# A change to a kernel

A Trainium2 kernel in raw Bass for eight cores. Each change is traced through the code before it is run; then its result is given, and at the end why.

## The reference

~~~python
import jax, jax.numpy as jnp
from jax import lax
D_MODEL = 2048
BATCH = 4
SEQ = 2048
DEPTH = 2
DEC_BATCH = 128
DEC_SEQ = 1
D_MIX_A = D_MODEL // 2
A_HEADS = 8
A_HEAD_DIM = D_MIX_A // A_HEADS
CHUNK = 128
D_MIX_B = D_MODEL // 2
POOL_WINDOWS = (2, 4, 8, 16)
POOL_GROUPS = 4
POOL_GROUP_DIM = D_MIX_B // POOL_GROUPS
POOL_BUF = 15
D_MIX_C = D_MODEL // 2
CONV_WIDTH = 31
CONV_BUF = CONV_WIDTH - 1
N_BRANCH = 3
N_IN = 2 * D_MIX_A + D_MIX_B + 2 * D_MIX_C + N_BRANCH * D_MODEL
D_FF = ((8 * D_MODEL // 3 + 255) // 256) * 256
LN_EPS = 1e-5
def layer_norm(x, g, b):
    xf = x.astype(jnp.float32)
    mu = jnp.mean(xf, axis=-1, keepdims=True)
    xc = xf - mu
    var = jnp.mean(xc * xc, axis=-1, keepdims=True)
    y = xc * lax.rsqrt(var + LN_EPS) * g.astype(jnp.float32) + b.astype(jnp.float32)
    return y.astype(x.dtype)
def chunk_spatial_mix(v, ws, bs):
    b, t, c = v.shape
    n_chunks = -(-t // CHUNK)
    pad = n_chunks * CHUNK - t
    vp = jnp.pad(v, ((0, 0), (0, pad), (0, 0))).reshape(b, n_chunks, CHUNK, A_HEADS, A_HEAD_DIM)
    causal = jnp.tril(jnp.ones((CHUNK, CHUNK), dtype=bool))
    wm = jnp.where(causal[None], ws, 0).astype(v.dtype)
    s = jnp.einsum('hij,bcjhd->bcihd', wm, vp) + jnp.transpose(bs)[None, None, :, :, None]
    return s.reshape(b, n_chunks * CHUNK, c)[:, :t]
def multiscale_pool(xb, prefix, w_group, scale):
    b, t, _ = xb.shape
    p_len = prefix.shape[1]
    ext = jnp.concatenate([prefix, xb], axis=1)
    extf = ext.astype(jnp.float32)
    cs = jnp.pad(jnp.cumsum(extf, axis=1), ((0, 0), (1, 0), (0, 0)))
    pos = jnp.arange(p_len, p_len + t)
    parts = []
    for g, w in enumerate(POOL_WINDOWS):
        lo = jnp.maximum(pos - w + 1, 0)
        cnt = (pos - lo + 1).astype(jnp.float32)
        sl = slice(g * POOL_GROUP_DIM, (g + 1) * POOL_GROUP_DIM)
        win = cs[:, pos + 1, sl] - cs[:, lo, sl]
        parts.append(win / cnt[None, :, None])
    pooled = (jnp.concatenate(parts, axis=-1) - extf[:, p_len:]).astype(xb.dtype)
    pg = pooled.reshape(b, t, POOL_GROUPS, POOL_GROUP_DIM)
    mixed = jnp.einsum('btgc,gcd->btgd', pg, w_group).reshape(b, t, D_MIX_B)
    return mixed * scale, ext[:, -POOL_BUF:]
def causal_depthwise_conv(c, prefix, w_dw, b_dw):
    ext = jnp.concatenate([prefix, c], axis=1)
    out = lax.conv_general_dilated(
        ext, w_dw[:, None, :].astype(ext.dtype), window_strides=(1,), padding='VALID',
        dimension_numbers=('NWC', 'WIO', 'NWC'), feature_group_count=D_MIX_C)
    return out + b_dw, ext[:, -CONV_BUF:]
def decoder_layer(x, pool_prefix, conv_prefix, alpha,
                  w_in, b_in, a_ln_g, a_ln_b, a_ws, a_bs, w_a_out,
                  b_w_group, b_scale, w_b_out,
                  c_w_dw, c_b_dw, c_ln_g, c_ln_b, w_c_out,
                  w_out, ln1_g, ln1_b, w_ffn_up, w_ffn_down, ln2_g, ln2_b):
    h = jnp.einsum('btd,dn->btn', x, w_in) + b_in
    s1 = 2 * D_MIX_A
    s2 = s1 + D_MIX_B
    s3 = s2 + 2 * D_MIX_C
    h_a, h_b, h_c, h_g = h[..., :s1], h[..., s1:s2], h[..., s2:s3], h[..., s3:]
    u, v = jnp.split(jax.nn.gelu(h_a, approximate=False), 2, axis=-1)
    v = layer_norm(v, a_ln_g, a_ln_b)
    y_a = jnp.einsum('btc,cd->btd', u * chunk_spatial_mix(v, a_ws, a_bs), w_a_out)
    pooled, pool_rows = multiscale_pool(h_b, pool_prefix, b_w_group, b_scale)
    y_b = jnp.einsum('btc,cd->btd', pooled, w_b_out)
    c_val, c_gate = jnp.split(h_c, 2, axis=-1)
    conv, conv_rows = causal_depthwise_conv(c_val * jax.nn.sigmoid(c_gate), conv_prefix, c_w_dw, c_b_dw)
    y_c = jnp.einsum('btc,cd->btd', jax.nn.silu(layer_norm(conv, c_ln_g, c_ln_b)), w_c_out)
    gates = jax.nn.sigmoid(h_g).reshape(h_g.shape[:-1] + (N_BRANCH, D_MODEL))
    merged = gates[..., 0, :] * y_a + gates[..., 1, :] * y_b + gates[..., 2, :] * y_c
    mix = jnp.einsum('btc,cd->btd', merged, w_out)
    x = layer_norm(alpha * x + mix, ln1_g, ln1_b)
    f_gate, f_up = jnp.split(jnp.einsum('btd,df->btf', x, w_ffn_up), 2, axis=-1)
    ffn = jnp.einsum('btf,fd->btd', jax.nn.silu(f_gate) * f_up, w_ffn_down)
    x = layer_norm(alpha * x + ffn, ln2_g, ln2_b)
    return x, pool_rows, conv_rows, v
def setup_inputs(seed: int = 0) -> dict:
    key = jax.random.key(seed)
    ks = jax.random.split(key, 26)
    beta = (8.0 * DEPTH) ** -0.25
    def nrm(k, shape, scale):
        return jax.random.normal(k, shape, jnp.float32) * scale
    def gain(k, shape):
        return 1.0 + nrm(k, shape, 0.02)
    L = DEPTH
    return {
        "x_prompt": nrm(ks[0], (BATCH, SEQ, D_MODEL), 1.0),
        "x_sample": nrm(ks[1], (DEC_BATCH, DEC_SEQ, D_MODEL), 1.0),
        "state_pool": nrm(ks[2], (L, DEC_BATCH, POOL_BUF, D_MIX_B), 1.0),
        "state_conv": nrm(ks[3], (L, DEC_BATCH, CONV_BUF, D_MIX_C), 1.0),
        "w_in": nrm(ks[4], (L, D_MODEL, N_IN), D_MODEL ** -0.5),
        "b_in": nrm(ks[5], (L, N_IN), 0.02),
        "a_ln_g": gain(ks[6], (L, D_MIX_A)),
        "a_ln_b": nrm(ks[7], (L, D_MIX_A), 0.02),
        "a_ws": nrm(ks[8], (L, A_HEADS, CHUNK, CHUNK), 0.5 * CHUNK ** -0.5),
        "a_bs": 1.0 + nrm(ks[9], (L, A_HEADS, CHUNK), 0.1),
        "w_a_out": nrm(ks[10], (L, D_MIX_A, D_MODEL), beta * D_MIX_A ** -0.5),
        "b_w_group": nrm(ks[11], (L, POOL_GROUPS, POOL_GROUP_DIM, POOL_GROUP_DIM), POOL_GROUP_DIM ** -0.5),
        "b_scale": 1.0 + nrm(ks[12], (L, D_MIX_B), 0.1),
        "w_b_out": nrm(ks[13], (L, D_MIX_B, D_MODEL), beta * D_MIX_B ** -0.5),
        "c_w_dw": nrm(ks[14], (L, CONV_WIDTH, D_MIX_C), CONV_WIDTH ** -0.5),
        "c_b_dw": nrm(ks[15], (L, D_MIX_C), 0.02),
        "c_ln_g": gain(ks[16], (L, D_MIX_C)),
        "c_ln_b": nrm(ks[17], (L, D_MIX_C), 0.02),
        "w_c_out": nrm(ks[18], (L, D_MIX_C, D_MODEL), beta * D_MIX_C ** -0.5),
        "w_out": nrm(ks[19], (L, D_MODEL, D_MODEL), beta * D_MODEL ** -0.5),
        "ln1_g": gain(ks[20], (L, D_MODEL)),
        "ln1_b": nrm(ks[21], (L, D_MODEL), 0.02),
        "w_ffn_up": nrm(ks[22], (L, D_MODEL, 2 * D_FF), D_MODEL ** -0.5),
        "w_ffn_down": nrm(ks[23], (L, D_FF, D_MODEL), beta * D_FF ** -0.5),
        "ln2_g": gain(ks[24], (L, D_MODEL)),
        "ln2_b": nrm(ks[25], (L, D_MODEL), 0.02),
    }
def reference(x_prompt, x_sample, state_pool, state_conv,
              w_in, b_in, a_ln_g, a_ln_b, a_ws, a_bs, w_a_out,
              b_w_group, b_scale, w_b_out,
              c_w_dw, c_b_dw, c_ln_g, c_ln_b, w_c_out,
              w_out, ln1_g, ln1_b, w_ffn_up, w_ffn_down, ln2_g, ln2_b):
    alpha = (2.0 * DEPTH) ** 0.25
    n_prompt = x_prompt.shape[0]
    yp = x_prompt
    ys = x_sample
    pool_p, conv_p, pool_s, conv_s, v_s = [], [], [], [], []
    for l in range(DEPTH):
        lw = (w_in[l], b_in[l], a_ln_g[l], a_ln_b[l], a_ws[l], a_bs[l], w_a_out[l],
              b_w_group[l], b_scale[l], w_b_out[l],
              c_w_dw[l], c_b_dw[l], c_ln_g[l], c_ln_b[l], w_c_out[l],
              w_out[l], ln1_g[l], ln1_b[l], w_ffn_up[l], w_ffn_down[l], ln2_g[l], ln2_b[l])
        pool0 = jnp.zeros((n_prompt, 0, D_MIX_B), yp.dtype)
        conv0 = jnp.zeros((n_prompt, CONV_BUF, D_MIX_C), yp.dtype)
        yp, pr, cr, _ = decoder_layer(yp, pool0, conv0, alpha, *lw)
        ys, ps, cs, vs = decoder_layer(ys, state_pool[l].astype(ys.dtype), state_conv[l].astype(ys.dtype), alpha, *lw)
        pool_p.append(pr)
        conv_p.append(cr)
        pool_s.append(ps)
        conv_s.append(cs)
        v_s.append(vs)
    new_pool_prompt = jnp.stack(pool_p, axis=0)
    new_conv_prompt = jnp.stack(conv_p, axis=0)
    new_pool_sample = jnp.stack(pool_s, axis=0)
    new_conv_sample = jnp.stack(conv_s, axis=0)
    new_chunk_v_sample = jnp.stack(v_s, axis=0)
    return (yp, ys, new_pool_prompt, new_conv_prompt, new_pool_sample, new_conv_sample, new_chunk_v_sample)
~~~

## The kernel

This version passes the check below. Parts that the changes do not touch are left out, as marked.

~~~python
import numpy as np
from contextlib import ExitStack
import concourse.bass as bass
import concourse.mybir as mybir
from concourse.bass_utils import run_bass_kernel_spmd
F32 = mybir.dt.float32
BF16 = mybir.dt.bfloat16
AF = mybir.ActivationFunctionType
ALU = mybir.AluOpType
AX = mybir.AxisListType
D = 2048
NIN = 11264
DFF = 5632
DEPTH = 2
# ... lines 15 to 26 left out
PV_WDW = 120
# ... lines 28 to 30 left out
        self.sem = stack.enter_context(nc.semaphore(name))
        self.name = name
        self.n = 0
        self.after = {}
        self.known = known
    def up(self, *key, by=1):
        self.n += by
        assert key not in self.after, (self.name, key)
        self.after[key] = self.n
        return by
    def at(self, *key):
        if self.known is None:
            return 1
        return self.known["sig", self.name][key]
# ... lines 45 to 48 left out
    def wait_ge(self, sig, value):
        if self.seen.get(sig.name, 0) < value:
            self.seen[sig.name] = value
            self.engine.wait_ge(sig.sem, value)
# ... lines 53 to 65 left out
        before = self.order[i - self.size] if i >= self.size else None
# ... lines 67 to 80 left out
        self.before = {}
# ... lines 82 to 139 left out
def packed_panels():
    keys = [key[1:] for key in panel_loads() if key[0] == 0 and key[1] not in ("sp", "sc", "ln")]
    return {key: n for n, key in enumerate(keys)}
PACKED = packed_panels()
def emit(nc, known):
    def din(name, shape):
        return nc.dram_tensor(name, list(shape), F32, kind="ExternalInput").ap()
    def dout(name, shape):
        return nc.dram_tensor(name, list(shape), F32, kind="ExternalOutput").ap()
    xin = din("xin", [NTOK, D])
    xinT = din("xinT", [D, NTOK])
    maskd = din("mask", [128, 1])
    invcd = din("invc", [128, 64])
    identd = din("ident", [128, 128])
    causd = din("causT", [128, 128])
    causHd = din("causH", [128, 30])
    seld = din("sel", [128, 4, 128])
    st_pool = din("st_pool", [DEPTH, 16, 15, 1024])
    st_conv = din("st_conv", [DEPTH, 16, 30, 1024])
    st_poolT = din("st_poolT", [DEPTH, 128, 8, 16, 15])
    st_convT = din("st_convT", [DEPTH, 128, 8, 16, 30])
    wpk = din("wpk", [DEPTH, len(PACKED), 128, 4096])
    b_wg = din("b_w_group", [DEPTH, 4, 256, 256])
    pvec = din("pvec", [DEPTH, 128, PV_N])
# ... lines 164 to 169 stand in the diff
    yp = dout("yp", [1024, D])
    ys = dout("ys", [16, D])
    o_pool_p = dout("o_pool_p", [DEPTH, 15, 1024])
    o_conv_p = dout("o_conv_p", [DEPTH, 30, 1024])
# ... lines 174 to 179 stand in the diff
            return st.enter_context(nc.sbuf_tensor(name, list(shape), dt))
        wsl = [sb(f"wsl{i}", [128, 4096], BF16) for i in range(5)]
        xT = sb("xT", [128, 16, NTOK], BF16)
        x = sb("x", [128, 9, D])
        big = sb("big", [128, 8560])
# ... lines 185 to 190 stand in the diff
        wmT = sb("wmT", [128, 8, 128], BF16)
        wmH = sb("wmH", [128, 8, 30], BF16)
        wdg = sb("wdg", [16, 8, 16], BF16)
        mask = sb("mask_s", [128, 1])
        epsT = sb("epsT", [128, 1])
        invc = sb("invc_s", [128, 64])
        stats = [sb(f"stats{i}", [128, 32]) for i in range(10)]
        gtail = sb("gtail", [128, 8, 46])
        hbtail = sb("hbtail", [128, 8, 31])
        poolS = sb("poolS", [128, 8, 16])
        convS = sb("convS", [128, 8, 16])
        gsig = [sb(f"gsig{i}", [128, 367]) for i in range(3)]
        sqb = [sb(f"sq{i}", [128, 357]) for i in range(2)]
        tmp = sb("tmp", [128, 1088])
        ps = [st.enter_context(nc.psum_tensor(f"ps{i}", [128, 512], F32)) for i in range(8)]
        psb = [p.bitcast(BF16) for p in ps]
        def part(base, off, shape, dt=F32):
            n = 1
            for s_ in shape[1:]:
                n *= s_
            if dt == F32:
                ap = base[:, off // 4:off // 4 + n]
            else:
                ap = base.bitcast(BF16)[:, off // 2:off // 2 + n]
            if len(shape) == 3:
                ap = ap.rearrange("p (a b) -> p a b", b=shape[2])
# ... lines 217 to 225 stand in the diff
        hbx = [part(xf_, A1 + i * 4276, [128, 1069]) for i in range(2)]
        ptA = part(xf_, A1 + 8552, [128, 1069])
        ptB = part(xf_, A1 + 12828, [128, 1069])
        cact = part(xf_, A1, [128, 8, 1070], BF16)
        awf = part(xf_, A2, [128, 8, 128])
        caus = part(xf_, A2 + 4096, [128, 128])
        awH = part(xf_, A2 + 4608, [128, 8, 30])
        causH = part(xf_, A2 + 5568, [128, 30])
        w00 = part(xf_, A2 + 5688, [128, 8])
        rst = part(xf_, A2 + 5720, [128, 512])
        rres = part(xf_, A2 + 7768, [128, 512])
        rmid = part(xf_, A2 + 9816, [128, 512], BF16)
        bmix = part(xf_, A2, [128, 8, 1070], BF16)
        vbf = part(xf_, A3, [128, 10, 1024], BF16)
        macc = part(xf_, A3, [128, 2, 1070])
        conv = part(big, 0, [128, 8, 1070])
        rowbuf = [part(big, i * 4096, [128, 1024]) for i in range(2)]
        merged = part(big, 0, [128, 16, 1070], BF16)
        hT = merged
        xb16 = part(tmp, 0, [128, 2048], BF16)
        WG = part(tmp, 0, [128, 8, 256], BF16)
        meanb = part(tmp, 0, [128, 357])
        rstdb = part(tmp, 1428, [128, 357])
# ... lines 249 to 252 left out
        def spread(ap, *dims):
            return bass.AP(ap.tensor, ap.offset, [list(ap.ap[0])] + [list(d) for d in dims])
        signals = {}
        def signal(name):
            s = Signal(nc, st, name, known)
            signals[name] = s
            return s
        cst = signal("cst_loaded")
# ... lines 261 to 266 left out
        xst = [signal(f"x{t}_stored") for t in range(9)]
# ... lines 268 to 271 left out
        full = signal("psum_full")
# ... lines 273 to 284 left out
        hb = signal("hbx_made")
        pl = signal("pooled_made")
        bm = signal("bmix_made")
# ... lines 288 to 294 stand in the diff
        var = signal("conv_var_made")
        cstd = signal("conv_std_made")
        cn = signal("conv_normalised")
# ... lines 298 to 319 left out
        def _(pe):
# ... lines 321 to 342 left out
            def transposes(l, at, t):
                R = rows_of(0 if at == "in" else l, t)
                W.wait_ge(consts, consts.at("identb"))
                W.wait_ge(xb, xb.at(l, at, t))
                for half in range(2):
                    b = open_bank("tr", l, at, t, half)
                    for kk in range(8):
                        k = half * 8 + kk
                        ins = pe.transpose(psb[b][:, kk * 128:kk * 128 + R], xb16[0:R, k * 128:(k + 1) * 128], identb[0:R, 0:R])
# ... lines 352 to 361 left out
            def b_block(l, ch, i):
                c0, n = BB[l][i]
                need_xT(l, "in", c0, n)
                need_panel(l, "b", ch // 2)
                matmuls(panel(16, 256, l, "b", ch // 2), 16, ch % 2 * 128, xT, c0, n, "hb", l, ch, i)
                if i == 2 and ch % 2:
# ... lines 368 to 379 stand in the diff
                W.wait_ge(pl, pl.at(l, 2 * g + 1))
                for dd in range(2):
                    for i, (c0, n) in enumerate(FB[l]):
                        matmuls(WG[:, 2 * g:2 * g + 2, :], 2, dd * 128, pooled, c0, n, "bm", l, 2 * g + dd, i)
            def branches_cb(l):
# ... lines 385 to 387 left out
                else:
# ... lines 389 to 398 left out
                    b_block(l, 0, 1)
                    transposes(l, "in", 8)
# ... lines 401 to 415 stand in the diff
                pool_mix(l, 3)
            def conv_stats(l, j):
# ... lines 418 to 420 left out
                for ch in range(8):
                    W.wait_ge(cv, cv.at(l, ch, 2))
                    W.wait_ge(cvs, cvs.at(l, ch))
                    ins = pe.matmul(ps[b][:, 0:n], lhsT=ones32[:, :], rhs=conv[:, ch, c0:c0 + n], start=ch == 0, stop=ch == 7)
                ins.then_inc(full.sem, full.up("sum", l, j))
                b = open_bank("sumsq", l, j)
                for ch in range(8):
                    W.wait_ge(sqs, sqs.at(l, j, ch))
                    ins = pe.matmul(ps[b][:, 0:n], lhsT=ones32[:, :], rhs=squares[ch % 5][:, 0:n], start=ch == 0, stop=ch == 7)
                    ins.then_inc(full.sem, full.up("sumsq", l, j, ch))
            def v_tile(l, at, c0, R):
                for hh in range(2):
                    b = open_bank("v", l, at, hh)
                    pe.matmul(ps[b][0:R, 0:512], lhsT=sel[:, hh, 0:R], rhs=row[:, 0:512], start=True, stop=False)
                    for k in range(16):
                        need_panel(l, "v", hh, k // 8)
                        ins = pe.matmul(ps[b][0:R, 0:512], lhsT=xT[:, k, c0:c0 + R],
# ... lines 438 to 483 left out
            def branch_a(l):
# ... lines 485 to 504 left out
                W.wait_ge(glx, glx.at(l, 7))
# ... lines 506 to 511 left out
            def merge(l):
                for dp in range(8):
                    for bi in BRANCHES:
                        src = (uT, bmix, cact)[bi]
# ... lines 516 to 529 left out
            def out_tile(l, db, t):
                R = rows_of(l, t)
# ... lines 532 to 540 left out
            def down_tile(l, j, db, t):
                R = rows_of(l, t)
# ... lines 543 to 596 left out
            W.wait_ge(cst, cst.at("all"))
# ... lines 598 to 604 left out
        def _(act):
            W = Waiter(act)
            def cast_x(l, at, t):
                order = (at, t) == ("mid", 0) or (at, t) == ("in", 0)
                R = rows_of(0 if at == "in" else l, t)
# ... lines 610 to 617 left out
            def evict_xT(l, at, t):
                R = rows_of(0 if at == "in" else l, t)
                for half in range(2):
                    W.wait_ge(full, full.at("tr", l, at, t, half))
                    src = psb[banks.of("tr", l, at, t, half)][:, 0:1024].rearrange("p (k c) -> p k c", c=128)[:, :, 0:R]
                    act.copy(out=xT[:, half * 8:half * 8 + 8, t * 128:t * 128 + R],
                             in_=src).then_inc(xTs.sem, xTs.up(l, at, t, half))
                    banks.give(xTs, "tr", l, at, t, half)
            def std(l, at, t):
                R = rows_of(l, t) if at != "v" else 16 if t == 8 else 128
# ... lines 628 to 644 left out
            def hb_evict(l, ch, i):
# ... lines 646 to 651 left out
                elif l:
                    for t in (2, 3):
                        W.wait_ge(xst[t], xst[t].at(0))
# ... lines 655 to 670 left out
            def conv_evict(l, ch):
                bias = PV(l, PV_CBD + ch)
                for i, (q0, n) in enumerate(QB[l]):
                    W.wait_ge(full, full.at("cv", l, ch, i))
                    b = ps[banks.of("cv", l, ch, i)]
                    m = 30 if q0 == 0 else 0
                    if m:
                        act.activation(out=conv[:, ch, COL_H:COL_E], in_=b[:, 0:30], func=AF.Identity, bias=bias, scale=1.0)
                    act.activation(out=conv[:, ch, q0 + m - 30:q0 + n - 30], in_=b[:, m:n], func=AF.Identity, bias=bias,
                                   scale=1.0).then_inc(cv.sem, cv.up(l, ch, i))
                    banks.give(cv, "cv", l, ch, i)
            def pool_mix_evict(l, g):
                W.wait_ge(mixw, mixw.at(l))
                if l:
                    for t in (4, 5, 6):
                        W.wait_ge(xst[t], xst[t].at(0))
# ... lines 687 to 693 left out
            def branches_cb(l):
# ... lines 695 to 697 left out
                else:
# ... lines 699 to 714 left out
                    cast_x(l, "in", 8)
                    hb_evict(l, 0, 1)
                    evict_xT(l, "in", 8)
# ... lines 718 to 732 stand in the diff
                pool_mix_evict(l, 3)
            def gelu_v(l, n, at, R):
                for hh in range(2):
# ... lines 736 to 741 left out
                    act.activation(out=vraw[n % 2][0:R, hh * 512:hh * 512 + 512], in_=ps[banks.of("v", l, at, hh)][0:R, 0:512],
                                   func=AF.Gelu).then_inc(vr.sem, vr.up(l, at, hh))
                    banks.give(vr, "v", l, at, hh)
            def conv_squares(l, j):
                c0, n = FB[l][j]
                W.wait_ge(gx, gx.at("cval", l, 7, 2))
                for ch in range(8):
                    W.wait_ge(cvs, cvs.at(l, ch))
                    W.wait_ge(cv, cv.at(l, ch, 2))
                    if ch >= 5:
                        W.wait_ge(full, full.at("sumsq", l, j, ch - 5))
                    elif j:
                        W.wait_ge(full, full.at("sumsq", l, j - 1, 7))
                    elif l:
# ... lines 756 to 778 left out
            def copy_rows(l, n, i, kind):
                W.wait_ge(ca, ca.at(l, 2, 7))
                for half in range(2):
                    W.wait_ge(full, full.at("rows", l, kind, half))
                    act.copy(out=rowbuf[i][0:n, half * 512:half * 512 + 512],
                             in_=ps[banks.of("rows", l, kind, half)][0:n, 0:512]).then_inc(tev.sem, tev.up(l, kind, half))
# ... lines 785 to 858 left out
            W.wait_ge(cst, cst.at("all"))
# ... lines 860 to 866 left out
        def _(dve):
            W = Waiter(dve)
            def stepped(ins):
                ins.then_inc(step.sem, step.up(step.n))
                W.wait_ge(step, step.n)
# ... lines 872 to 884 left out
            def ln_row(l, at, t):
                R = rows_of(l, t)
# ... lines 887 to 896 left out
            def evict_x(l, at, t, db, first, sig, *key):
                R = rows_of(l, t)
# ... lines 899 to 901 left out
                if first:
                    ins = dve.scalar_tensor_tensor(out=xs, in0=xs, scalar=ALPHA, in1=p, op0=ALU.mult, op1=ALU.add)
                else:
                    ins = dve.tensor_tensor(out=xs, in0=xs, in1=p, op=ALU.add)
                ins.then_inc(sig.sem, sig.up(*key))
                banks.give(sig, *key)
            def x_stats(l, at, t, dbs, sig):
                R = rows_of(l, t)
# ... lines 910 to 926 left out
            def states(l):
                W.wait_ge(*slot_loads[l, "sp"])
                st3 = slotf[slots.of(l, "sp")][:, 0:1920].rearrange("p (c b k) -> p c b k", c=8, k=15)
                if l:
                    for t in (3, 4):
                        W.wait_ge(xst[t], xst[t].at(0))
                for g, w in enumerate(POOL_W):
                    for ch in (2 * g, 2 * g + 1):
                        if w > 2:
                            ins = dve.reduce_sum(out=poolS[:, ch, :], in_=st3[:, ch, :, 16 - w:15], axis=AX.X)
                        else:
                            ins = dve.tensor_copy(out=poolS[:, ch, :], in_=st3[:, ch, :, 14])
                stepped(ins)
                slots.give(step, l, "sp")
                for half in range(2):
                    W.wait_ge(*slot_loads[l, "sc", half])
                    st4 = slotf[slots.of(l, "sc", half)][:, 0:1920].rearrange("p (c b k) -> p c b k", c=4, k=30)
                    for c4 in range(4):
                        ch = half * 4 + c4
                        wcol = PV_WDW + ch * 31
                        w3 = spread(pv[:, l, wcol:wcol + 30], [0, 16], [1, 30])
                        t3 = (ptA, ptB)[ch % 2][:, 0:480].rearrange("p (b k) -> p b k", k=30)
                        stepped(dve.tensor_tensor(out=t3, in0=st4[:, c4, :, :], in1=w3, op=ALU.mult))
                        if c4 == 3:
                            slots.give(step, l, "sc", half)
                        stepped(dve.reduce_sum(out=convS[:, ch, :], in_=t3, axis=AX.X))
# ... lines 953 to 955 left out
            def glu_block(l, ch, i):
                c0, n = BB[l][i]
                g = gsig[(gs.at("cg", l, ch, i) - 1) % 3]
                G = glu[ch % 2]
                bias = PV(l, PV_BIN + 24 + ch)
# ... lines 961 to 967 stand in the diff
                if i == 2:
                    if l:
# ... lines 970 to 981 left out
                if i == 2:
                    lo = 0 if l == 0 else 30
                    W.wait_ge(gx, gx.n)
                    dve.tensor_scalar(out=G[:, lo:60], in0=G[:, lo:60], scalar1=mask[:, 0:1], scalar2=None,
                                      op0=ALU.mult).then_inc(glx.sem, glx.up(l, ch))
            def conv_sample(l, ch):
                W.wait_ge(sts, sts.at(l))
# ... lines 989 to 1002 stand in the diff
                w = POOL_W[g]
                lo = 0 if l == 0 else 30
# ... lines 1005 to 1007 left out
                elif l:
                    for t in (1, 2, 4):
                        W.wait_ge(xst[t], xst[t].at(0))
                stepped(dve.tensor_scalar(out=B[:, lo:45], in0=B[:, lo:45], scalar1=mask[:, 0:1], scalar2=None, op0=ALU.mult))
                cur = B
                off = lo
                for sh, dst in [(1, ptA), (2, ptB), (4, ptA), (8, ptB)][:g + 1]:
                    no = off + sh
                    stepped(dve.tensor_tensor(out=dst[:, no:1069], in0=cur[:, no:1069], in1=cur[:, off:1069 - sh], op=ALU.add))
                    cur = dst
                    off = no
                P = pooled[:, ch % 2, :]
# ... lines 1020 to 1024 left out
                stepped(dve.tensor_tensor(out=cur[:, 45:61], in0=cur[:, 45:61], in1=invc[:, g * 16:g * 16 + 16], op=ALU.mult))
# ... lines 1026 to 1028 left out
                stepped(dve.tensor_tensor(out=poolS[:, ch, :], in0=poolS[:, ch, :], in1=hnew, op=ALU.add))
                dve.scalar_tensor_tensor(out=P[:, COL_S:COL_H], in0=poolS[:, ch, :], scalar=1.0 / w, in1=hnew, op0=ALU.mult,
                                         op1=ALU.subtract).then_inc(pl.sem, pl.up(l, ch))
# ... lines 1032 to 1042 stand in the diff
                    ln_row(0, "ln2", 6)
                    ln_row(0, "ln2", 7)
# ... lines 1045 to 1051 stand in the diff
                mix_weights(l)
# ... lines 1053 to 1064 stand in the diff
                for hh in range(2):
                    W.wait_ge(vr, vr.at(l, at, hh))
                    ins = ln_stats(l, "v", at, R, [(hh, vraw[n % 2][0:R, hh * 512:hh * 512 + 512])])
                stepped(ins)
                ln_mean(l, "v", at, R, 2)
            def v_norm(l, n, at, R):
                src = vraw[n % 2][0:R, :]
                W.wait_ge(vgl, vgl.at(l))
                ln_scale(l, "v", at, R, src, vgb[0:R, 0, :])
                ins = dve.scalar_tensor_tensor(out=src if at == 8 else vbf[0:R, at, :], in0=src, scalar=stats[at][0:R, 26:27],
                                               in1=vgb[0:R, 1, :], op0=ALU.mult, op1=ALU.add)
                ins.then_inc(lnd.sem, lnd.up(l, "v", at))
                if at == 8:
                    W.wait_ge(lnd, lnd.n)
                    dve.tensor_copy(out=vbf[0:R, 8, :], in_=src).then_inc(vb.sem, vb.up(l, 8))
            def conv_mean(l, j):
                n = FB[l][j][1]
                W.wait_ge(full, full.at("sum", l, j))
                stepped(dve.tensor_scalar(out=meanb[:, 0:n], in0=ps[banks.of("sum", l, j)][:, 0:n], scalar1=1.0 / 1024,
                                          scalar2=None, op0=ALU.mult))
                banks.give(step, "sum", l, j)
                stepped(dve.tensor_tensor(out=rstdb[:, 0:n], in0=meanb[:, 0:n], in1=meanb[:, 0:n], op=ALU.mult))
                W.wait_ge(full, full.at("sumsq", l, j, 7))
                dve.scalar_tensor_tensor(out=rstdb[:, 0:n], in0=ps[banks.of("sumsq", l, j)][:, 0:n], scalar=1.0 / 1024,
                                         in1=rstdb[:, 0:n], op0=ALU.mult, op1=ALU.subtract).then_inc(var.sem, var.up(l, j))
                banks.give(var, "sumsq", l, j)
            def conv_norm(l, j):
                c0, n = FB[l][j]
                for ch in range(8):
                    c = conv[:, ch, c0:c0 + n]
                    ins = dve.tensor_tensor(out=c, in0=c, in1=meanb[:, 0:n], op=ALU.subtract)
# ... lines 1096 to 1111 left out
            def mix_tail(l):
                for kind, c0, n in (("mix_s", COL_S, 16), ("mix_h", COL_H, 30))[:2 - l]:
                    for hh in range(2):
                        W.wait_ge(full, full.at(kind, l, hh))
                        dst = uT[:, hh * 4:hh * 4 + 4, c0:c0 + n]
                        src = ps[banks.of(kind, l, hh)][:, 0:4 * n].rearrange("p (h c) -> p h c", c=n)
                        dve.tensor_tensor(out=dst, in0=src, in1=dst, op=ALU.mult).then_inc(mx.sem, mx.up(l, kind, hh))
                        banks.give(mx, kind, l, hh)
            def branch_a(l):
                vt = v_tiles(l)
                if l:
                    for t in (6, 7, 8):
                        W.wait_ge(xst[t], xst[t].at(0))
# ... lines 1125 to 1206 left out
            W.wait_ge(cst, cst.at("all"))
            dve.tensor_copy(out=identb[:], in_=ident[:]).then_inc(consts.sem, consts.up("identb"))
# ... lines 1209 to 1224 left out
        def _(pool):
# ... lines 1226 to 1244 left out
            def xT_piece(i):
                c0, n = (BB[0] + ((COL_F, 68),))[i]
                src = xinT.rearrange("(k p) n -> p k n", p=128)[:, :, c0:c0 + n]
                pool.dma_start(out=xT[:, :, c0:c0 + n], in_=src).then_inc(xTl[i].sem, xTl[i].up("all", by=16))
            for key in panel_loads():
# ... lines 1250 to 1259 left out
                if key == (0, "b", 0):
                    xT_piece(3)
                    pool.dma_start(out=sel[:, :, :], in_=seld).then_inc(sell.sem, sell.up("all", by=16))
                if key[1:] == ("c", 2):
                    if key[0]:
                        W.wait_ge(full, full.at("tr", 1, "in", 8, 1))
                    for g in range(4):
                        pool.dma_start(out=WG[:, 2 * g:2 * g + 2, :], in_=b_wg[key[0], g].rearrange("(c p) d -> p c d", p=128)
                                       ).then_inc(wgl.sem, wgl.up(key[0], g, by=16))
        @block.sync
        def _(sp):
            W = Waiter(sp)
            def mix_consts(l):
                if l:
                    W.wait_ge(xb, xb.at(l, "in", 5))
                    for t in (4, 5):
                        W.wait_ge(xst[t], xst[t].at(0))
                sp.dma_start(out=awf, in_=awsT[l].rearrange("p (h i) -> p h i", i=128)).then_inc(lc.sem, lc.up(l, 0, by=16))
                sp.dma_start(out=caus, in_=causd).then_inc(lc.sem, lc.up(l, 1, by=16))
                sp.dma_start(out=awH, in_=awsHd[l].rearrange("p (h i) -> p h i", i=30)).then_inc(lc.sem, lc.up(l, 2, by=16))
                sp.dma_start(out=causH, in_=causHd).then_inc(lc.sem, lc.up(l, 3, by=16))
                sp.dma_start(out=w00, in_=aw00[l].partition_broadcast(128)).then_inc(lc.sem, lc.up(l, 4, by=16))
                sp.dma_start(out=rst, in_=rowst[l]).then_inc(lc.sem, lc.up(l, 5, by=16))
            def store_rows(l):
                for half in range(2):
                    cols = slice(half * 512, half * 512 + 512)
                    W.wait_ge(tev, tev.at(l, "c", half))
                    sp.dma_start(out=o_conv_p[l][:, cols], in_=rowbuf[0][0:30, cols]).then_inc(rows.sem, rows.up(l, "cp", half, by=16))
                    sp.dma_start(out=o_conv_s[l][:, 29, cols], in_=rowbuf[0][30:46, cols]
                                 ).then_inc(rows.sem, rows.up(l, "cn", half, by=16))
                for half in range(2):
                    cols = slice(half * 512, half * 512 + 512)
                    W.wait_ge(tev, tev.at(l, "b", half))
# ... lines 1293 to 1306 stand in the diff
                sp.dma_start(out=o_v_s[l], in_=vraw[0][0:16, :]).then_inc(vstored.sem, vstored.up(l, by=16))
                store_rows(l)
                W.wait_ge(gx, gx.at("br", l, 7, 0, 1, 2))
                for t in range(9):
                    R = rows_of(l, t)
                    src = xkeep if l else xin
                    if l:
                        W.wait_ge(xst[t], xst[t].at(0))
                    sp.dma_start(out=x[0:R, t, :], in_=src[t * 128:t * 128 + R, :]).then_inc(xld[t].sem, xld[t].up(l, by=16))
                for t in range(9):
                    R = rows_of(l, t)
                    W.wait_ge(lnd, lnd.at(l, "ln2", t))
                    dst = xkeep[t * 128:t * 128 + R, :] if l == 0 else ys if t == 8 else yp[t * 128:t * 128 + 128, :]
                    sp.dma_start(out=dst, in_=x[0:R, t, :]).then_inc(xst[t].sem, xst[t].up(l, by=16))
            for t in range(9):
                W.wait_ge(xst[t], xst[t].at(1))
# ... lines 1323 to 1329 left out
def build_program():
    known = None
    for _ in range(2):
        nc = bass.Bass("TRN2", target_bir_lowering=False)
# ... lines 1334 to 1336 left out
def _prep_inputs(inp):
    f = lambda a: np.ascontiguousarray(np.asarray(a, dtype=np.float32))
    xp = f(inp["x_prompt"])
    xs = f(inp["x_sample"])
    sp = f(inp["state_pool"])
    sc = f(inp["state_conv"])
    b_in = f(inp["b_in"])
    L = DEPTH
    pvec = np.zeros((L, 128, PV_N), np.float32)
    fm = lambda v: v.reshape(L, -1, 128).transpose(0, 2, 1)
    pvec[:, :, PV_BIN:PV_BIN + 88] = fm(b_in)
    pvec[:, :, PV_BSC:PV_BSC + 8] = fm(f(inp["b_scale"]))
    pvec[:, :, PV_CBD:PV_CBD + 8] = fm(f(inp["c_b_dw"]))
    pvec[:, :, PV_CLG:PV_CLG + 8] = fm(f(inp["c_ln_g"]))
# ... lines 1351 to 1356 stand in the diff
    awsT = np.ascontiguousarray(a_ws.transpose(0, 3, 1, 2)).reshape(L, 128, 1024)
    halo = np.concatenate([np.arange(98, 128), np.arange(68, 98), np.arange(0, 68)])
    awsH = np.ascontiguousarray(awsT.reshape(L, 128, 8, 128)[:, halo, :, 98:128]).reshape(L, 128, 240)
    a_bs = f(inp["a_bs"]).reshape(L, 1024)
    aw00 = np.ascontiguousarray(a_ws[:, :, 0, 0]).reshape(L, 8)
    rowst = np.zeros((L, 128, 512), np.float32)
    sel = np.zeros((128, 4, 128), np.float32)
    for part in (0, 32, 64):
        rowst[:, part:part + 2] = b_in[:, 1024:2048].reshape(L, 2, 512)
        rowst[:, part + 2:part + 4] = a_bs.reshape(L, 2, 512)
        for j in range(4):
            sel[part + j, j] = 1.0
    ident = np.eye(128, dtype=np.float32)
    causT = np.triu(np.ones((128, 128), np.float32))
    causH = np.ascontiguousarray(causT[halo, 98:128])
# ... lines 1372 to 1378 stand in the diff
    w_out = f(inp["w_out"])
    w_down = f(inp["w_ffn_down"])
    w_br = [f(inp[k]) for k in ("w_a_out", "w_b_out", "w_c_out")]
    def lay(w, r0, nr, c0, nc):
        return w[r0:r0 + nr, c0:c0 + nc].reshape(nr // 128, 128, nc).transpose(1, 0, 2)
    wpk = np.zeros((L, len(PACKED), 128, 4096), np.float32)
    for l in range(L):
        for key, i in PACKED.items():
# ... lines 1387 to 1389 left out
            elif kind == "f":
                p = [lay(w_up[l], 0, D, at[0] * 128, 128), lay(w_up[l], 0, D, DFF + at[0] * 128, 128)]
            elif kind == "b":
                p = [lay(w_in[l], 0, D, 2048 + at[0] * 256, 256)]
            elif kind == "v":
                p = [lay(w_in[l], at[1] * 1024, 1024, 1024 + at[0] * 512, 512)]
            elif kind == "u":
                p = [lay(w_in[l], 0, D, at[0] * 256, 256)]
            elif kind == "gate":
                p = [lay(w_in[l], 0, D, 5120 + at[1] * 2048 + at[0] * 256, 256)]
            elif kind == "br":
                p = [lay(w_br[at[1]][l], 0, 1024, at[0] * 256, 256)]
            elif kind == "out":
# ... lines 1403 to 1432 left out
def kernel(**inputs):
# ... lines 1434 to 1438 left out
    R = res.results
# ... lines 1440 to 1458 left out
~~~

## The check

Each version is built for the chip and then run in the instruction-level simulator with its race detector on. The run must end, and the outputs must be finite and agree with the reference within bounds. A version can fail by a data race, a semaphore race, a deadlock, NaN or inf, wrong values, a read of memory that it has not written, or a refusal by the build. The simulator fills memory that was never written with NaN and refuses most reads of bytes that still belong to an earlier tile.

## Change 1, to the kernel above

~~~diff
--- before.py
+++ after.py
@@ -164,6 +164,8 @@
     rowv = din("rowv", [DEPTH, 2, 1024])
     lnv = din("lnv", [DEPTH, 4, D])
     awsT = din("awsT", [DEPTH, 128, 8 * 128])
+    ident4d = din("ident4", [128, 32])
+    wdw4d = din("wdw4", [DEPTH, 128, 256])
     awsHd = din("awsH", [DEPTH, 128, 8 * 30])
     rowst = din("rowst", [DEPTH, 128, 512])
     aw00 = din("a_w00", [DEPTH, 8])
@@ -174,6 +176,7 @@
     o_pool_s = dout("o_pool_s", [DEPTH, 16, 15, 1024])
     o_conv_s = dout("o_conv_s", [DEPTH, 16, 30, 1024])
     o_v_s = dout("o_v_s", [DEPTH, 16, 1024])
+    gkeep = [nc.dram_tensor(f"gkeep{i}", [128, 1088], BF16, kind="Internal").ap() for i in range(2)]
     xkeep = nc.dram_tensor("xkeep", [WIDTH[0], D], F32, kind="Internal").ap()
     with ExitStack() as st:
         def sb(name, shape, dt=F32):
@@ -185,6 +188,7 @@
         pv = sb("pv", [128, DEPTH, PV_N])
         ident = sb("ident_s", [128, 128])
         identb = sb("identb", [128, 128], BF16)
+        ident4 = sb("ident4_s", [128, 32])
         ones32 = sb("ones32", [128, 128])
         sel = sb("sel_s", [128, 4, 128], BF16)
         row = sb("row", [128, 512], BF16)
@@ -217,9 +221,11 @@
             return ap
         xf_ = x[:, :, :].rearrange("p a b -> p (a b)")
         A1, A2, A3 = 17120, 34240, 51360
-        glu = [part(xf_, i * 2168, [128, 1084], BF16) for i in range(2)]
-        dgb = part(xf_, 4336, [128, 31, 128], BF16)
-        pooled = part(xf_, 12272, [128, 2, 1070], BF16)
+        glu = [part(xf_, i * 2176, [128, 1088], BF16) for i in range(2)]
+        tapw = [part(xf_, 4352 + i * 2048, [128, 32, 32], BF16) for i in range(2)]
+        pooled = part(xf_, 8448, [128, 2, 1070], BF16)
+        wdw4 = part(xf_, 12728, [128, 256])
+        shifted = [part(xf_, A3 + i * 8656, [128, 4, 1082], BF16) for i in range(2)]
         vraw = [part(xf_, i * 4096, [128, 1024]) for i in range(2)]
         vgb = part(xf_, 8192, [128, 2, 1024])
         uT = part(xf_, 0, [128, 8, 1070], BF16)
@@ -288,7 +294,10 @@
         gs = signal("gsig_made")
         gx = signal("gsig_used")
         glx = signal("glu_made")
-        dg = signal("diag_made")
+        dg = signal("taps_made")
+        wdl = signal("taps_loaded")
+        gst = [signal(f"glu{i}_stored") for i in range(2)]
+        shl = [signal(f"glu{i}_shifted") for i in range(2)]
         cv = signal("conv_made")
         cvs = signal("conv_sample_made")
         sqs = signal("square_made")
@@ -368,12 +377,14 @@
                     slots.give(full, l, "b", ch // 2)
             def conv_pe(l, ch):
                 W.wait_ge(dg, dg.at(l, ch))
-                W.wait_ge(glx, glx.at(l, ch))
+                W.wait_ge(shl[ch % 2], shl[ch % 2].at(l, ch, 3))
                 for i, (q0, n) in enumerate(QB[l]):
                     b = open_bank("cv", l, ch, i)
-                    for k in range(31):
-                        ins = pe.matmul(ps[b][:, 0:n], lhsT=dgb[:, k, :], rhs=glu[ch % 2][:, q0 + k:q0 + k + n],
-                                        start=k == 0, stop=k == 30)
+                    for m in range(8):
+                        for g in range(4):
+                            ins = pe.matmul(ps[b][32 * g:32 * g + 32, 0:n], lhsT=tapw[ch % 2][:, g * 8 + m, :],
+                                            rhs=shifted[ch % 2][:, g, q0 + 4 * m:q0 + 4 * m + n],
+                                            start=m == 0, stop=m == 7, tile_position=(0, 32 * g))
                     ins.then_inc(full.sem, full.up("cv", l, ch, i))
             def pool_mix(l, g):
                 W.wait_ge(wgl, wgl.at(l, 3))
@@ -401,15 +412,15 @@
                     c_block(l, 0, 2)
                     c_block(l, 1, 2)
                     b_block(l, 0, 2)
-                conv_pe(l, 0)
                 for ch in range(2, 8):
                     for i in range(3):
                         c_block(l, ch, i)
                     if ch % 2:
                         pool_mix(l, ch // 2 - 1)
-                    conv_pe(l, ch - 1)
+                    conv_pe(l, ch - 2)
                     for i in range(3):
                         b_block(l, ch - 1, i)
+                conv_pe(l, 6)
                 for i in range(3):
                     b_block(l, 7, i)
                 conv_pe(l, 7)
@@ -718,15 +729,15 @@
                     c_gate(l, 0, 2)
                     c_gate(l, 1, 2)
                     hb_evict(l, 0, 2)
-                conv_evict(l, 0)
                 for ch in range(2, 8):
                     for i in range(3):
                         c_gate(l, ch, i)
                     if ch % 2:
                         pool_mix_evict(l, ch // 2 - 1)
-                    conv_evict(l, ch - 1)
+                    conv_evict(l, ch - 2)
                     for i in range(3):
                         hb_evict(l, ch - 1, i)
+                conv_evict(l, 6)
                 for i in range(3):
                     hb_evict(l, 7, i)
                 conv_evict(l, 7)
@@ -961,7 +972,7 @@
                 W.wait_ge(gs, gs.at("cg", l, ch, i))
                 W.wait_ge(full, full.at("cval", l, ch, i))
                 if ch >= 2:
-                    W.wait_ge(full, full.at("cv", l, ch - 2, 2))
+                    W.wait_ge(gst[ch % 2], gst[ch % 2].at(l, ch - 2))
                 elif l:
                     W.wait_ge(xst[0], xst[0].at(0))
                 p = ps[banks.of("cval", l, ch, i)]
@@ -989,14 +1000,19 @@
                 W.wait_ge(glx, glx.at(l, ch))
                 dve.scalar_tensor_tensor(out=conv[:, ch, COL_S:COL_H], in0=gtail[:, ch, 30:46], scalar=PV(l, PV_WDW + ch * 31 + 30),
                                          in1=convS[:, ch, :], op0=ALU.mult, op1=ALU.add).then_inc(cvs.sem, cvs.up(l, ch))
-            def diag(l, ch):
-                if ch:
-                    W.wait_ge(full, full.at("cv", l, ch - 1, 2))
-                elif l:
-                    W.wait_ge(xst[1], xst[1].at(0))
-                wb = pv[:, l, PV_WDW + ch * 31:PV_WDW + ch * 31 + 31]
-                dve.tensor_tensor(out=dgb, in0=spread(identb[:, :], [0, 31], [1, 128]), in1=spread(wb, [1, 31], [0, 128]),
+            def taps(l, ch):
+                W.wait_ge(wdl, wdl.at(l))
+                if ch >= 2:
+                    W.wait_ge(full, full.at("cv", l, ch - 2, 2))
+                dve.tensor_tensor(out=tapw[ch % 2], in0=spread(ident4[:, :], [0, 32], [1, 32]),
+                                  in1=spread(wdw4[:, ch * 32:ch * 32 + 32], [1, 32], [0, 32]),
                                   op=ALU.mult).then_inc(dg.sem, dg.up(l, ch))
+            def pad_glu(l):
+                if l:
+                    W.wait_ge(xst[0], xst[0].at(0))
+                for i in range(2):
+                    ins = dve.memset(glu[i][:, 1084:1088], 0.0)
+                stepped(ins)
             def pool_windows(l, ch):
                 B = hbx[ch % 2]
                 g = ch // 2
@@ -1032,11 +1048,12 @@
                 W.wait_ge(pl, pl.n)
             def branches_cb(l):
                 if l == 0:
-                    diag(l, 0)
+                    pad_glu(l)
                     for what, ch, i in START_C:
                         if what == "c":
                             glu_block(l, ch, i)
                 else:
+                    pad_glu(l)
                     glu_block(l, 0, 0)
                     ln_row(0, "ln2", 5)
                     glu_block(l, 1, 0)
@@ -1045,7 +1062,6 @@
                     glu_block(l, 0, 1)
                     ln_row(0, "ln2", 8)
                     glu_block(l, 1, 1)
-                    diag(l, 0)
                     glu_block(l, 0, 2)
                     glu_block(l, 1, 2)
                 states(l)
@@ -1053,12 +1069,13 @@
                 conv_sample(l, 0)
                 conv_sample(l, 1)
                 for ch in range(2, 8):
-                    diag(l, ch - 1)
+                    taps(l, ch - 2)
                     pool_windows(l, ch - 2)
                     for i in range(3):
                         glu_block(l, ch, i)
                     conv_sample(l, ch)
-                diag(l, 7)
+                taps(l, 6)
+                taps(l, 7)
                 pool_windows(l, 6)
                 pool_windows(l, 7)
             def v_stats(l, n, at, R):
@@ -1293,14 +1310,35 @@
                     sp.dma_start(out=o_pool_p[l][:, cols], in_=rowbuf[1][0:15, cols]).then_inc(rows.sem, rows.up(l, "pp", half, by=16))
                     sp.dma_start(out=o_pool_s[l][:, 14, cols], in_=rowbuf[1][15:31, cols]
                                  ).then_inc(rows.sem, rows.up(l, "all" if half else "pn", by=16))
+            def shift_glu(l, ch):
+                i = ch % 2
+                W.wait_ge(glx, glx.at(l, ch))
+                if ch >= 2:
+                    W.wait_ge(shl[i], shl[i].at(l, ch - 2, 3))
+                    W.wait_ge(full, full.at("cv", l, ch - 2, 2))
+                elif l:
+                    W.wait_ge(shl[i], shl[i].n)
+                    for t in (6, 7, 8):
+                        W.wait_ge(xst[t], xst[t].at(0))
+                sp.dma_start(out=gkeep[i], in_=glu[i]).then_inc(gst[i].sem, gst[i].up(l, ch, by=16))
+                W.wait_ge(gst[i], gst[i].at(l, ch))
+                for s in range(4):
+                    src = bass.AP(gkeep[i].tensor, gkeep[i].offset + s, [[1088, 32], [32 * 1088, 4], [1, 1082]])
+                    sp.dma_start(out=shifted[i][32 * s:32 * s + 32, :, :], in_=src).then_inc(shl[i].sem, shl[i].up(l, ch, s, by=16))
+            sp.dma_start(out=ident4[:], in_=ident4d).then_inc(cst.sem, cst.up("id4", by=16))
             sp.dma_start(out=pv[:], in_=pvec.rearrange("l p n -> p l n")).then_inc(cst.sem, cst.up(0, by=16))
             sp.dma_start(out=ident[:], in_=identd).then_inc(cst.sem, cst.up(1, by=16))
             sp.dma_start(out=mask[:], in_=maskd).then_inc(cst.sem, cst.up(2, by=16))
             sp.dma_start(out=invc[:], in_=invcd).then_inc(cst.sem, cst.up("all", by=16))
             for l in range(DEPTH):
+                if l:
+                    W.wait_ge(xst[1], xst[1].at(0))
+                sp.dma_start(out=wdw4, in_=wdw4d[l]).then_inc(wdl.sem, wdl.up(l, by=16))
                 mix_consts(l)
                 sp.dma_start(out=o_pool_s[l][:, 0:14, :], in_=st_pool[l][:, 1:15, :]).then_inc(moved.sem, moved.up("pool", l, by=16))
                 sp.dma_start(out=o_conv_s[l][:, 0:29, :], in_=st_conv[l][:, 1:30, :]).then_inc(moved.sem, moved.up("conv", l, by=16))
+                for ch in range(8):
+                    shift_glu(l, ch)
                 W.wait_ge(full, full.at("bm", l, 7, 2))
                 sp.dma_start(out=vgb, in_=rowv[l].partition_broadcast(128)).then_inc(vgl.sem, vgl.up(l, by=16))
                 W.wait_ge(lnd, lnd.at(l, "v", 8))
@@ -1351,6 +1389,8 @@
     pvec[:, :, PV_CLB:PV_CLB + 8] = fm(f(inp["c_ln_b"]))
     wdw = f(inp["c_w_dw"])
     pvec[:, :, PV_WDW:PV_WDW + 248] = wdw.reshape(L, 31, 8, 128).transpose(0, 3, 2, 1).reshape(L, 128, 248)
+    w32 = np.concatenate([wdw, np.zeros((L, 1, 1024), np.float32)], axis=1)
+    wdw4 = w32.reshape(L, 8, 4, 8, 4, 32).transpose(0, 2, 5, 3, 4, 1).reshape(L, 128, 256)
     rowv = np.stack([f(inp["a_ln_g"]), f(inp["a_ln_b"])], axis=1)
     lnv = np.stack([f(inp["ln1_g"]), f(inp["ln1_b"]), f(inp["ln2_g"]), f(inp["ln2_b"])], axis=1)
     a_ws = f(inp["a_ws"])
@@ -1372,7 +1412,7 @@
     shared = {
         "ident": ident, "causT": causT, "causH": causH, "sel": sel, "rowst": rowst, "awsH": awsH,
         "b_w_group": f(inp["b_w_group"]), "pvec": pvec, "rowv": np.ascontiguousarray(rowv), "lnv": np.ascontiguousarray(lnv),
-        "awsT": awsT, "a_w00": aw00,
+        "awsT": awsT, "a_w00": aw00, "wdw4": np.ascontiguousarray(wdw4), "ident4": np.tile(np.eye(32, dtype=np.float32), (4, 1)),
     }
     w_in = f(inp["w_in"])
     w_up = f(inp["w_ffn_up"])
~~~

### Trace

**Step 1, the hunks.**
- 164: inputs `ident4` [128,32] and `wdw4` [2,128,256].
- 174: two DRAM buffers `gkeep` [128,1088] bf16.
- 185: SBUF `ident4`, 128 bytes per partition.
- 217: inside `x`, `glu` widens to 1088 columns; `tapw` replaces `dgb`; `pooled` moves; `wdw4` and `shifted` are new.
- 288: signals `dg` (renamed), `wdl`, `gst[2]`, `shl[2]`.
- 368: `conv_pe` becomes 8 steps × 4 column tiles.
- 401, 718: convolution of `ch - 2` on PE and ACT, one channel block later.
- 961: `glu_block` waits on `gst`.
- 989, 1032, 1045, 1053: `taps` and `pad_glu` replace `diag`.
- 1293: `shift_glu` and three loads on SP.
- 1351, 1372: host arrays.

**Step 2, bytes in `x`.** `glu` is 0–2176 and 2176–4352. `tapw` is 4352–6400–8448. `pooled` takes 2·1070·2 = 4280 bytes, to 12728. `wdw4` takes 1024, to 13752, below A1 = 17120. `shifted` takes 4·1082·2 = 8656 each, 51360–68672, below 73728. Nothing overlaps among the convolution buffers. `vbf` and `macc` share A3 but belong to later stages.

SBUF grows by 128 bytes. With `NTOK` read as 1168 and `PV_N` as 368, the printed buffers are 40960 + 37376 + 73728 + 34240 + 2944 + 22884 for the small ones = 212132 bytes, against about 212,800 usable. The two widths are inferred, and no overflow shows.

**Step 3, the arithmetic.** `shifted[32s+c, g, col]` comes from offset `s + 1088*(c + 32g) + col`, which is glu channel 32g+c at col+s. `wdw4` reshapes taps into (m, s), tap = 4m+s, and is transposed to rows (s,c), columns (ch,g,m). `tapw[:, g*8+m, :]` therefore multiplies tap 4m+s and sums s through K = 128. Output partition 32g+j is channel 32g+j. Tap 31 is zero and meets column 1084, which `pad_glu` zeroes. The furthest `shifted` read is 1054+28 = 1082, its width. Values agree.

**Step 4, PSUM.** Four groups are open in one bank, each with its own `start=m == 0`. The Trainium skill's PSUM page says that first_mm clears only the bank × written quadrants, and that groups in different quadrants are independent. Outputs at 0, 32, 64, 96 match `tile_position=(0, 32 * g)`. The one increment is on the last matmul, and matmuls complete in order. Legal.

**Step 5, does the ring deadlock?** ch = 2: `glu_block(2)` needs `gst[0]` of 0, which in layer 0 needs only `glx(0)`. PE then runs conv 0 from `taps(0)` and `shl[0]` = 64. ch = 4: `glu_block(4)` needs the store of 2, for which SP needs cv(0); conv 0 was issued at ch = 2. Last: `taps(7)` needs cv(5), issued at ch = 7 after `pool_mix(2)`, whose `pl(5)` comes from `pool_windows(5)` earlier on DVE. ACT evicts in the order PE opens. No cycle appears.

**Step 6, semaphores and DRAM.** SP waits `gst` before the four reads. `gkeep[i]` is rewritten only after `shl[i].at(l, ch - 2, 3)`, the full 64. `shifted[i]` is rewritten only after cv(ch-2, 2). `cst.at("all")` is now 80 and covers `id4`, since all five increments are needed. Ordered.

**Step 7, layer 1 overwrites of old `x` rows.** Could the `wdw4` load hit tile 1 while ACT still casts it? SP reaches it after its wait on `lnd` for ln2 tile 8, which DVE issues after `glu_block(l, 0, 0)`. That block needs products from xT columns of its first block, hence the early casts. Ordered, with the block's exact columns in left-out lines. `shifted` over tiles 6–8 waits on their stores, and `glx(1,0)` follows the third column block, after the transposes of tile 8.

`pad_glu(1)` writes columns 1084–1087, in tile 0, after only `xst[0]`. That is a store and not the ACT cast of tile 0. The earlier first write also waited on `cval`. Whether a `std` wait inside `ln_row` orders the cast stands in left-out lines, so a race is possible there and not shown.

**Step 8, who writes every byte that the store reads?** `sp.dma_start(out=gkeep[i], in_=glu[i])` reads all 1088 columns. In layer 0, `lo` = 0 and the columns are filled, with the pad zeroed. In layer 1, `lo = 0 if l == 0 else 30`, and `conv_evict` treats q0 == 0 as the halo case that exists only in layer 0, so layer 1's glu begins at column 30.

What lies in columns 0–29 then? For `glu[0]`, bytes 0–60 of tile 0, that is `x[:, 0, 0:15]` in float32 from layer 0's ln2. For `glu[1]`, bytes 2176–2236 of the same tile. They were written, so this is no read of unwritten memory.

Read as bf16, every other element is the low half of a float32. Its exponent bits are eight nearly random mantissa bits, all ones about once in 256. Per buffer there are 15·128 = 1920 such halves, about 7 or 8 of them NaN or inf. The store carries them to `gkeep`, and the shifted loads into the first columns of `shifted`.

**Step 9, does arithmetic consume them?** Layer 1 matmuls start at q0 = 30, so `rhs` begins at column 30 of `shifted`. With shift s, that is glu column 30+s or later. The non-finite elements reach no output, yet they pass through DMAs declared bf16. The former code read glu only through matmul slices starting at q0, so it did not move these columns. Outputs stay right if the simulator lets a copy carry such values; a finiteness test on transferred data fails at layer 1, block 0.

**Step 10, operands.** `taps` multiplies two fp32 SBUF operands starting at partition 0, bf16 out. `ident4` arrives under `cst`, and `wdw4` under `wdl`, waited on in `taps`. The DMA destination takes partitions from dim 0. All are legal.

**Step 11, weighing.** The layout, arithmetic, ring and PSUM groups hold. Two places remain. In layer 1 the full-width store moves float32 remnants as bf16, with non-finite patterns nearly certain in the data. The `pad_glu` write is ordered by the store of tile 0 alone, with its other orderings unseen. The first is certain in the data and ranks ahead, so the forecast is non-finite values on the way, with a pass possible if copies are not tested.

Verdict before the run: it produces NaN or inf (chance of passing: 42 in 100).

### Result

The version produced NaN or inf.

~~~text
NonfiniteError: x has 7 nan elements, 0.005026424632352941%
~~~

## Trying a fix

Step 8 found this. `x has 7 nan elements` at 0.005026424632352941% means 139264 elements, exactly 128 × 1088, the size of the new full-width `glu` store. Layer 1 must define columns 0–29 before that store; `pad_glu` can zero both buffers once, also ordered after tile 0's cast.

~~~diff
--- before.py
+++ after.py
@@ -1011,4 +1011,7 @@
                 if l:
                     W.wait_ge(xst[0], xst[0].at(0))
+                    W.wait_ge(xb, xb.at(l, "in", 0))
+                    for i in range(2):
+                        dve.memset(glu[i][:, 0:30], 0.0)
                 for i in range(2):
                     ins = dve.memset(glu[i][:, 1084:1088], 0.0)
~~~

Layer 1 writes `glu` only from column 30, so zeros in columns 0–29 last through all eight channel blocks, and the convolution reads none of them. The added `xb` wait asks for a cast that the first `cval` product likely needs anyway, so a deadlock is unlikely. No space is added. The remaining risk is a race over old `x` rows or a later fault that the non-finite stop hid. Chance of passing: 82 in 100.

The patched version passed the check.

The run confirms that finite values in columns 0–29 of both layer 1 buffers end the error (not run on a chip). The patch cures the fault for the check and gives up no part of the change. "Layer 1 must define columns 0–29" is too strong: a store of columns 30–1087 only would also avoid reading them. The `xb` wait was not tested alone, and the need for it, like the convolution's first column, rests on left-out lines.

## Why change 1 failed

The deciding rule follows from the message and the passing run: a DMA's values are tested for finiteness, whether or not anything later computes with them. Before the change, the printed readers of `glu` were matmul slices that start at `q0` and the mask multiply on DVE over `G[:, lo:60]`, so layer 1's leftover columns were never moved, provided its first `q0` is 30 (`QB` is left out). The DMA page calls the default operation a memcpy, so a chip should be unharmed (not run).

On a chip. Only the checker objects to this; by the code and the pages no harm to the result on a chip follows (not run).

The trace in hindsight. The forecast before the run of change 1 was right, and by the real cause. Step 8 decided it with 7 or 8 expected elements, and step 9 added the finiteness test as a condition, now confirmed.

One detail of step 1 is false: hunk 1293 adds two loads on SP besides `shift_glu`, those of `ident4` and `wdw4`, not three. The slip touches nothing that follows. Step 9 is also wrong that the former code read `glu` only through matmul slices: the mask multiply in `glu_block` reads `G[:, lo:60]`. In layer 1 `lo` is 30, so it does not read columns 0–29 and the conclusion stands.

Left-out lines carried `NTOK` and `PV_N` in step 2, the `pad_glu` doubt in step 7 and q0 = 30 in step 9. Of "layer 1, block 0" in step 9, the patched version confirms the layer, since its new lines run only under `if l:`. The block is only likely, since the message does not say.

The second doubt, `pad_glu` behind `xst[0]` alone, is not settled by the patched version, which adds a wait on the cast of tile 0. Its run raised nothing against the quadrant groups, the ring or the space.

To carry over. When a change copies a whole buffer that was formerly read only in slices, check for each layer which columns its producer writes, and what an earlier view of another dtype left in the rest.
